# A change to a kernel

A Trainium2 kernel in raw Bass. Each change is traced through the code before it is run; then its result is given, and at the end why.

## The inputs

From the reference program:

~~~python
D_MODEL = 1024
BATCH = 1
SEQ = 256
DEPTH = 2
GRID_W = 64
CTX_LEN = 256
EPS = 1e-6
F32 = jnp.float32
SSD_HEADS = 8
SSD_HEAD_DIM = 64
SSD_INNER = SSD_HEADS * SSD_HEAD_DIM
SSD_GROUPS = 2
SSD_STATE = 128
SSD_CHUNK = 128
SSD_CONV = 3
SSD_GN = SSD_GROUPS * SSD_STATE
SSD_XB = SSD_INNER + SSD_GN
SSD_CONV_DIM = SSD_XB + SSD_GN
ATTN_HEADS = 8
ATTN_KV_HEADS = 2
ATTN_HEAD_DIM = 64
ATTN_Q_PER_KV = ATTN_HEADS // ATTN_KV_HEADS
ATTN_INNER = ATTN_HEADS * ATTN_HEAD_DIM
ATTN_KV_INNER = ATTN_KV_HEADS * ATTN_HEAD_DIM
ATTN_BLOCK = 128
ATTN_SCALE = ATTN_HEAD_DIM ** -0.5
ROPE_THETA = 10000.0
ROPE_AXIS_DIM = ATTN_HEAD_DIM // 2
HY_WIDTH = 512
HY_CONV = 3
HY_BANDS = 16
HY_EMB = 1 + 2 * HY_BANDS
HY_HIDDEN = 64
HY_FAST_DECAY_PCT = 0.3
HY_SLOW_DECAY_PCT = 1.5
HY_TARGET = 1e-2
D_MIX = SSD_INNER + ATTN_INNER + HY_WIDTH
D_FF = ((8 * D_MODEL // 3 + 255) // 256) * 256
N_MOD = 6
OFF_K = 0
OFF_V = OFF_K + ATTN_KV_INNER
OFF_XB = OFF_V + ATTN_KV_INNER
~~~

The reference program's inputs, by name, type and shape:

~~~text
x: float32 [1, 256, 1024]
c: float32 [1, 1024]
ctx: float32 [1, 256, 1024]
c_ctx: float32 [1024]
w_mod: float32 [2, 1024, 6144]
b_mod: float32 [2, 6144]
norm1_g: float32 [2, 1024]
w_in: float32 [2, 1024, 3856]
ssd_conv_w: float32 [2, 3, 1024]
ssd_conv_b: float32 [2, 1024]
ssd_a_log: float32 [2, 2, 8]
ssd_dt_bias: float32 [2, 2, 8]
ssd_d: float32 [2, 8]
ssd_norm_g: float32 [2, 512]
q_norm_g: float32 [2, 64]
k_norm_g: float32 [2, 64]
attn_norm_g: float32 [2, 512]
hy_conv_w: float32 [2, 3, 1536]
hy_conv_b: float32 [2, 1536]
hy_w1: float32 [2, 33, 64]
hy_b1: float32 [2, 64]
hy_freq: float32 [2, 64]
hy_w2: float32 [2, 64, 64]
hy_b2: float32 [2, 64]
hy_w3: float32 [2, 64, 1024]
hy_bias: float32 [2, 512]
hy_norm_g: float32 [2, 512]
w_out: float32 [2, 1536, 1024]
norm2_g: float32 [2, 1024]
w_gu: float32 [2, 1024, 5632]
w_down: float32 [2, 2816, 1024]
final_g: float32 [1024]
~~~

## The kernel

This version passes the check below. Parts that the changes do not touch are left out, as marked.

~~~python
import numpy as np
import concourse.bass as bass
from concourse import mybir
from contextlib import ExitStack
F32 = mybir.dt.float32
F32R = mybir.dt.float32r
ACT = mybir.ActivationFunctionType
ALU = mybir.AluOpType
AX_X = mybir.AxisListType.X
P = 128
D = 1024
L = 256
T = 2 * L
DEPTH = 2
KD = D // P
EPS = 1e-6
HEADS, HD = 8, 64
QKW = (HEADS + 2) * HD
GN = 256
NFREQ = 4
DFF = 2816
MODB = 6 * KD
CW = 256
OFF_K, OFF_XB, OFF_DT, OFF_C, OFF_Q, OFF_Z, OFF_HY = 0, 256, 1024, 1040, 1296, 1808, 2320
V_BMOD, V_N1, V_N2, V_SSDG, V_ATTG, V_HYG, V_SCB, V_HCB, V_FIN = 0, 48, 56, 64, 68, 72, 76, 84, 96
NA = 104
V_SCW, V_HCW, V_C, V_CC = NA, NA + 24, NA + 60, NA + 68
NB = 76
NV = NA + NB
W_IN = ([("xbc", OFF_XB + CW * i, i) for i in range(3)] + [("xbc", OFF_C, 3)]
# ... lines 31 to 33 left out
FFN = [(0, 6), (6, 5)]
STAGES = [("in", 15, 15), ("out", 8, 4), ("gu0", 12, 12), ("down0", 8, 4), ("gu1", 10, 10), ("down1", 8, 4)]
def plan():
    at, g, q = {}, 0, 0
    for l in range(DEPTH):
        for name, chunks, pairs in STAGES:
            at[l, name] = (g, q)
            g, q = g + chunks, q + pairs
    return at
PLAN = plan()
LAST_CHUNK = PLAN[DEPTH - 1, "down1"][0] + 7
HALF = 4 * CW
SMALL_LOADS = 18
CONV_CHUNKS = sum(kind in ("xbc", "hy") for kind, _, _ in W_IN)
CONV_BANK = (5, 6, 7, 0)
MODS = DEPTH * MODB // 2
MODS_BEFORE, MODS_IN, MODS_SSD, MODS_ATT = 9, 15, 8, 16
PV_BEFORE = (0, 8 * T // P)
def ffn_at(l, part):
    return l * sum(n for _, n in FFN) + sum(n for _, n in FFN[:part])
def constants():
# ... lines 55 to 80 left out
    row, col = np.repeat(np.arange(L // 64), 64).astype(f4), np.tile(np.arange(64), L // 64).astype(f4)
# ... lines 82 to 86 left out
def backbone(nc, x, c, ctx_in, c_ctx, w_mod, b_mod, norm1_g, w_in, ssd_conv_w, ssd_conv_b, ssd_a_log,
             ssd_dt_bias, ssd_d, ssd_norm_g, q_norm_g, k_norm_g, attn_norm_g, hy_conv_w, hy_conv_b,
             hy_w1, hy_b1, hy_freq, hy_w2, hy_b2, hy_w3, hy_bias, hy_norm_g, w_out, norm2_g, w_gu,
             w_down, final_g, k_sq, k_fwd, k_inv, k_feats, k_decay, k_rope, out):
    with ExitStack() as stack:
        base = (nc.sbuf_base + 63) // 64 * 64
        KB = 1024
        def at(name, kb, shape, dt=F32):
            return nc.alloc_sbuf_tensor_at(name, [P] + shape, dt, offset=base + int(kb * KB))
        def sem(name):
            return stack.enter_context(nc.semaphore(name))
        xT = at("xT", 0, [KD, T])
        h_hi, h_lo = at("h_hi", 16, [KD, T], F32R), at("h_lo", 32, [KD, T], F32R)
        f_hi, f_lo = at("f_hi", 48, [12, T], F32R), at("f_lo", 72, [12, T], F32R)
        w_raw = at("w_raw", 96, [2, 8 * CW])
        w_hi, w_lo = at("w_hi", 112, [2, 8 * CW], F32R), at("w_lo", 128, [2, 8 * CW], F32R)
        m_raw = at("m_raw", 144, [2, 8 * CW])
        qk = at("qk", 160, [4, QKW])
        v_nat = at("v_nat", 170, [4, 2 * HD])
        spec = at("spec", 172, [5, 512])
        csT = at("csT", 182, [T])
        gate = at("gate", 160, [2, T])
        hidden = at("hidden", 164, [2, T])
        c_sq = at("c_sq", 184, [6, P])
        c_fwd = at("c_fwd", 187, [2, 6 * P])
        c_inv = at("c_inv", 193, [NFREQ, L])
        c_rope = at("c_rope", 197, [2, 2, HD])
        vecT = at("vecT", 198, [DEPTH, NV])
        modv = at("modv", 199.5, [DEPTH, MODB, 2])
        amod = at("amod", 200.25, [DEPTH, 2, KD, 2])
        qkg = at("qkg", 200.5, [DEPTH, 2, HD])
        wdt, wdt_lo = at("wdt", 201.5, [8, 16]), at("wdt_lo", 201.5, [8, 16], F32R)
        wdt_hi = at("wdt_hi", 202, [8, 16], F32R)
        m_row = at("m_row", 202.5, [CW])
        bc16 = at("bc16", 203.5, [DEPTH, 3, 16])
        hyc, msel, eps1 = at("hyc", 203.875, [4]), at("msel", 203.90625, [2]), at("eps1", 203.9375, [1])
        cact = at("cact", 204, [KD, 32])
        dtr, dt, adt, cs, ncs, tot, etot = (
            at(n, 205 + 0.25 * i, [4, 16]) for i, n in enumerate(("dtr", "dt", "adt", "cs", "ncs", "tot", "etot")))
        dab, ecs = at("dab", 206.75, [4, 16]), at("ecs", 206.75, [4, 16])
        dmx, wst = at("dmx", 207, [4, 16]), at("wst", 207, [4, 16])
# ... lines 128 to 153 left out
        em = at("em", 40, [4, T])
# ... lines 155 to 165 left out
        ps = stack.enter_context(nc.psum_tensor("ps", [P, 8, 512], F32))
        MOD, STAT = 4, 5
        ident, ones, trif, trib = (c_sq[:, i, :] for i in range(4))
        w_full = [sem("w_full0"), sem("w_full1")]
        w_hi_done = sem("w_hi_done")
        w_lo_pool, w_lo_dve = sem("w_lo_pool"), sem("w_lo_dve")
        w_used = sem("w_used")
        pair_free = [sem("pair_free0"), sem("pair_free1")]
        m_full = [sem("m_full0"), sem("m_full1")]
        mod_done = sem("mod_done")
        consts_full, x_full, small_full, hyw_full = sem("consts_full"), sem("x_full"), sem("small_full"), sem("hyw_full")
        wdt_full, wdt_hi_done, wdt_split = sem("wdt_full"), sem("wdt_hi_done"), sem("wdt_split")
        out_stored = sem("out_stored")
        conv_init = sem("conv_init")
        ffn_hi, ffn_lo = sem("ffn_hi"), sem("ffn_lo")
        reached = {e: sem(f"{e}_reached") for e in ("pe", "act", "dve")}
        S = {name: sem(name) for name in (
            "x_transposed", "xT_ready", "vec_transposed", "cact_ready",
            "eps_ready", "cact_cleared", "msel_ready", "mod_rows_copied", "first_mods", "row_ready", "row_turned", "filt_psum", "spec_ready", "arg_ready", "sine_ready", "taps_ready", "spectra_psum",
            "squares", "square_summed", "rstd_ready", "hf_ready", "hm_ready", "h_hi_ready", "h_ready", "dt_psum", "dt_rows", "dt_turned",
            "dt_abs", "softplus_tail", "adt_ready", "cums_psum", "decays_arg", "xs_transposed", "xsn_ready",
            "bnat_ready", "g_cst_psum", "g_cst_ready", "cum_rows", "diff_ready", "decay_exp", "mt_ready",
            "y_head_done", "state_ready", "yoff_psum", "xw_ready", "state_psum", "yoff_read", "y_gated", "y_rms", "y_normed",
            "feat_psum", "f_hi_ready",
            "head_ss", "head_rms", "heads_ready", "heads_transposed", "qkT_ready", "scores", "row_max",
            "probs_ready", "probT_psum", "probT_ready", "pv_done", "o_ready", "o_rms", "o_normed",
            "vx_transposed", "vn_ready", "spec_psum", "yspec_ready", "conv_psum", "yhy_part",
            "hy_sq", "hy_summed", "hy_rms", "yhy_normed", "y_fin_ready", "y_fin_psum", "y_nat_ready",
            "dve_link", "act_link")}
        class Program:
            def __init__(self, eng, me):
                self.eng, self.me = eng, me
                self.made, self.seen, self.points = {}, {}, 0
            def sig(self, ins, name):
                self.made[name] = self.made.get(name, 0) + 1
                ins.then_inc(S[name], 1)
            def after(self, name, k=1):
                if k == 0:
                    return
                self.seen[name] = self.seen.get(name, 0) + k
                self.eng.wait_ge(S[name], self.seen[name])
            def own(self, name):
                self.eng.wait_ge(S[name], self.made[name])
            def link(self, ins):
                self.sig(ins, f"{self.me}_link")
            def settle(self):
                self.own(f"{self.me}_link")
            def chain(self, ins):
                self.link(ins)
                self.settle()
            def barrier(self):
                self.points += 1
                self.eng.drain().then_inc(reached[self.me], 1)
                for e in ("pe", "act", "dve"):
                    if e != self.me:
                        self.eng.wait_ge(reached[e], self.points)
        def tokens(l):
            return T if l == 0 else L
        def tile_orders(d):
            return (2, 3, 0, 1) if d == 0 else (3, 2, 1, 0)
        updates = [(d, s, tile_orders(d)[s], tile_orders(d)[s + 1]) for d in range(2) for s in range(3)]
        def per_head(src, t, d):
            return src[:, t, 8 * d:8 * d + 8].unsqueeze(2).to_broadcast([P, 8, HD])
        def heads(ap):
            return ap.rearrange("p (h d) -> p h d", d=HD)
        block = stack.enter_context(nc.Block())
        @block.sync
        def _(sp):
            sp.dma_start(x_nat[:, 0:2, :], x[0].rearrange("(t p) d -> p t d", p=P)).then_inc(x_full, 16)
            sp.dma_start(x_nat[:, 2:4, :], ctx_in[0].rearrange("(t p) d -> p t d", p=P)).then_inc(x_full, 16)
            for dst, src in ((c_sq, k_sq), (c_fwd, k_fwd), (c_inv, k_inv), (c_rope, k_rope)):
                sp.dma_start(dst[:], src).then_inc(consts_full, 16)
            def load_mod(m):
                if m >= 2:
                    sp.wait_ge(mod_done, m - 1)
                src = w_mod[m // 24].rearrange("(k p) n -> p k n", p=P)
                sp.dma_start(m_raw[:, m % 2, :].rearrange("p (k n) -> p k n", n=CW),
                             src[:, :, (m % 24) * CW:(m % 24 + 1) * CW]).then_inc(m_full[m % 2], 16)
            def load_w(g, src, nk, step=0):
                if g >= 2:
                    sp.wait_ge(w_lo_pool, step + (g - 1))
                    sp.wait_ge(w_lo_dve, step + (g - 1))
                sp.dma_start(w_raw[:, g % 2, 0:nk * CW].rearrange("p (k n) -> p k n", n=CW), src)\
                    .then_inc(w_full[g % 2], 16)
            def load_small(l):
                for dst, src in ((t_w1[0:33, :], hy_w1[l]), (t_w2[0:64, :], hy_w2[l]), (t_w3[0:64, :], hy_w3[l]),
                                 (hyc[0:64, 0:1], hy_b1[l].rearrange("(p o) -> p o", o=1)),
                                 (hyc[0:64, 1:2], hy_freq[l].rearrange("(p o) -> p o", o=1)),
                                 (hyc[0:64, 2:3], hy_b2[l].rearrange("(p o) -> p o", o=1)),
                                 (t_hyb[0:1, :], hy_bias[l].rearrange("(o n) -> o n", o=1)),
                                 (t_feats[0:33, :], k_feats), (t_decay[:], k_decay)):
                    sp.dma_start(dst, src).then_inc(hyw_full, 16)
                sp.dma_start(wdt[:], w_in[l].rearrange("(k p) n -> p k n", p=P)[:, :, OFF_DT:OFF_DT + 16])\
                    .then_inc(wdt_full, 16)
            def load_in(l, j):
                load_w(PLAN[l, "in"][0] + j, w_in[l].rearrange("(k p) n -> p k n", p=P)[:, :, W_IN[j][1]:W_IN[j][1] + CW], 8)
# ... lines 262 to 304 left out
        def _(pool):
            def split(g, step=0):
                pool.wait_ge(w_hi_done, step * 2 + (2 * g + 1))
                nc.gpsimd.tensor_tensor(w_lo[:, g % 2, 0:HALF], w_raw[:, g % 2, 0:HALF],
                                        w_hi[:, g % 2, 0:HALF].bitcast(F32), ALU.subtract).then_inc(w_lo_pool, 1)
            for l in range(DEPTH):
                pool.wait_ge(wdt_full, 16 * (l + 1))
                nc.gpsimd.tensor_copy(wdt_hi[:], wdt[:]).then_inc(wdt_hi_done, 1)
                pool.wait_ge(wdt_hi_done, l + 1)
                nc.gpsimd.tensor_tensor(wdt_lo[:], wdt[:], wdt_hi[:].bitcast(F32), ALU.subtract).then_inc(wdt_split, 1)
                g = PLAN[l, "in"][0]
                for j in range(len(W_IN)):
                    split(g + j)
                for stage, loops, body in (("out", 2, 4), ("gu0", 6, 2), ("down0", 2, 4), ("gu1", 5, 2), ("down1", 2, 4)):
                    g = PLAN[l, stage][0]
                    with pool.Fori(0, loops) as i:
                        for j in range(body):
                            split(g + j, i * body)
        @block.tensor
        def _(pe):
# ... lines 325 to 327 left out
            def mod_rows(m, bank=5):
                pe.wait_ge(m_full[m % 2], 16 * (m // 2 + 1))
                c0 = (m % 2) * CW
                for half in range(2):
                    for j in range(4):
                        k = 2 * j + half
                        last = mm(ps[32 * j:32 * j + 32, bank, c0:c0 + CW], cact[:, k, :],
                                  m_raw[:, m % 2, k * CW:(k + 1) * CW], start=(half == 0), stop=(half == 1))
                last.then_inc(mod_done, 1)
            def turn_row(m):
                p.after("row_ready")
                for j in range(2):
                    i = 2 * m + j
                    last = mm(ps[:, MOD, 2 * i:2 * i + 2], m_row[:, j * P:(j + 1) * P], msel[:], start=True, stop=True)
                p.sig(last, "row_turned")
            def product(g, q, first, final, nk, k0, n, hi, lo, step=0, half=0, token_tiles=None):
                pe.wait_ge(w_lo_pool, step + (g + 1))
                pe.wait_ge(w_lo_dve, step + (g + 1))
                if first and q >= 2:
                    pe.wait_ge(pair_free[q % 2], half + q // 2)
                b, s = 2 * (q % 2), g % 2
                if token_tiles is None:
                    for j in range(2):
                        o = ps[:, b + j, 0:n]
                        for k in range(nk):
# ... lines 353 to 355 left out
                            last = mm(o, w_lo[:, s, w], hi[:, k0 + k, 0:n], start=False, stop=final and k == nk - 1)
                else:
                    for t in range(token_tiles):
                        o = ps[:, b + t // 2, (t % 2) * CW:(t % 2 + 1) * CW]
                        tok = slice(t * P, (t + 1) * P)
                        for k in range(nk):
                            w = slice(k * CW, (k + 1) * CW)
                            mm(o, hi[:, k, tok], w_hi[:, s, w], start=(k == 0), stop=False)
                            mm(o, hi[:, k, tok], w_lo[:, s, w], start=False, stop=False)
                            last = mm(o, lo[:, k, tok], w_hi[:, s, w], start=False, stop=(k == nk - 1))
                last.then_inc(w_used, 1)
            def project(l, stage, nk, n):
                g0, q0 = PLAN[l, stage]
                with pe.Fori(0, 2) as i:
                    for j in range(4):
                        product(g0 + j, q0 + j // 2, j % 2 == 0, j % 2 == 1, nk, nk * (j % 2), n, f_hi, f_lo,
                                step=i * 4, half=i)
            def stats(n):
                for k in range(KD):
                    p.after("squares")
                    p.sig(mm(ps[:, STAT, 0:n], ones, sqr[:, k % 2, 0:n], start=(k == 0), stop=(k == KD - 1)), "square_summed")
            def to_features(nat, tiles):
                for f in range(4):
                    for t in range(tiles):
                        last = transpose(ps[:, f, t * P:(t + 1) * P], nat[:, t, f * P:(f + 1) * P], ident)
                    p.sig(last, "feat_psum")
            pe.wait_ge(consts_full, 64)
            pe.wait_ge(x_full, 32)
            for k in range(KD):
                if k >= 4:
                    p.after("xT_ready")
                for t in range(4):
                    last = transpose(ps[:, k % 4, t * P:(t + 1) * P], x_nat[:, t, k * P:(k + 1) * P], ident)
                p.sig(last, "x_transposed")
            for l in range(DEPTH):
                n = tokens(l)
                tiles = n // P
                pe.wait_ge(hyw_full, 16 * 9 * (l + 1))
                p.sig(mm(ps[0:64, 6, 0:L], t_w1[0:33, :], t_feats[0:33, :], start=True, stop=True), "filt_psum")
                stats(T)
                p.after("sine_ready")
                p.sig(mm(ps[0:64, 7, 0:L], t_w2[0:64, :], t_h[0:64, 0, :], start=True, stop=True), "filt_psum")
                if l == 0:
                    pe.wait_ge(small_full, 16 * SMALL_LOADS)
                    for i in range(DEPTH):
                        transpose(ps[:, 6, i * NV:i * NV + NA], stag[0:NA, i, 0, :], ident[0:NA, 0:NA])
                        last = transpose(ps[:, 6, i * NV + NA:(i + 1) * NV], stag[0:NB, i, 1, :], ident[0:NB, 0:NB])
                    p.sig(last, "vec_transposed")
                    p.after("cact_ready")
# ... lines 405 to 423 left out
                p.sig(last, "spectra_psum")
                pe.wait_ge(wdt_split, l + 1)
                p.after("spec_ready")
                for k in range(KD):
# ... lines 428 to 435 left out
                for j, (kind, col, idx) in enumerate(W_IN):
# ... lines 437 to 442 left out
                    if j == 0:
                        p.after("dt_rows")
                        for t in range(4):
                            last = transpose(ps[:, 7, t * 16:(t + 1) * 16], csT[0:16, t * P:(t + 1) * P], ident[0:16, 0:16])
                        p.sig(last, "dt_turned")
                if l == 0:
# ... lines 449 to 451 left out
                for t in range(4):
                    mm(ps[:, 6, t * 16:t * 16 + 8], trif, adt[:, t, 0:8], start=True, stop=True)
                    mm(ps[:, 6, t * 16 + 8:t * 16 + 16], trib, adt[:, t, 8:16], start=True, stop=True)
                    last = mm(ps[:, 6, 64 + t * 16:64 + t * 16 + 16], ones, adt[:, t, :], start=True, stop=True)
                p.sig(last, "cums_psum")
                for t in range(4):
                    for k in range(4):
                        transpose(ps[:, t, k * P:(k + 1) * P], xbc[:, k, t * P:(t + 1) * P], ident)
                    for k in range(2):
                        o = (t % 2) * GN + k * P
                        last = transpose(ps[:, 5 + 2 * (t // 2), o:o + P], xbc[:, 4 + k, t * P:(t + 1) * P], ident)
                    p.sig(last, "xs_transposed")
                p.after("xsn_ready", 4)
                for t in range(tiles):
                    for gr in range(2):
                        tok = slice(t * P, (t + 1) * P)
                        mm(ps[:, gr, tok], xbc[:, 4 + gr, tok], xbc[:, 6 + gr, tok], start=True, stop=True)
                p.after("bnat_ready")
                for t in range(tiles):
                    last = transpose(ps[0:16, 5, t * P:(t + 1) * P], cs[:, t, :], ident)
                p.sig(last, "g_cst_psum")
                p.after("g_cst_ready")
                for h in range(HEADS + 1):
                    if h > 0:
                        p.after("diff_ready")
                    if h < HEADS:
                        for d in range(2):
                            i = d * HEADS + h
                            last = mm(ps[:, 6 + d, 0:n], ident[0:16, i:i + 1].to_broadcast([16, P]), csT[0:16, 0:n],
                                      start=True, stop=True)
                        p.sig(last, "cum_rows")
                    if h > 0:
                        p.after("mt_ready")
                        hd = slice((h - 1) * HD, h * HD)
                        for t in range(tiles):
                            for d in range(2):
                                last = mm(ps[:, t, hd], mt[:, 2 * ((h - 1) % 2) + d, t * P:(t + 1) * P], xsn[:, t, hd],
                                          start=(d == 0), stop=(d == 1))
                        p.sig(last, "y_head_done")
                    if l == 0:
                        if h > 0:
                            turn_row(MODS_BEFORE + MODS_IN + h - 1)
                        if h < HEADS:
                            mod_rows(MODS_BEFORE + MODS_IN + h)
                def update_psum(u):
                    t = updates[u][2]
                    p.after("xw_ready")
                    for gr in range(2):
                        last = mm(ps[:, 5 + 2 * (u % 2), gr * 256:(gr + 1) * 256], bnat[:, t, gr * P:(gr + 1) * P],
                                  mt[:, u % 2, gr * 256:(gr + 1) * 256], start=True, stop=True)
                    p.sig(last, "state_psum")
                update_psum(0)
# ... lines 504 to 587 left out
                for part, (c0, cnt) in enumerate(FFN):
                    g0, q0 = PLAN[l, f"gu{part}"]
                    with pe.Fori(0, cnt) as i:
                        for j in range(2):
                            product(g0 + j, q0 + j, True, True, 8, 0, n, h_hi, h_lo, step=i * 2, half=i)
                    pe.wait_ge(ffn_lo, ffn_at(l, part) + cnt)
                    project(l, f"down{part}", cnt, n)
                p.barrier()
# ... lines 596 to 602 left out
        def _(act):
            A = nc.scalar.activation
# ... lines 605 to 620 left out
            for dst, src in loads:
                act.dma_start(dst, src).then_inc(small_full, 16)
            def norm(n, src):
                for k in range(KD):
                    if k >= 2:
                        p.after("square_summed")
                    p.sig(A(sqr[:, k % 2, 0:n], src[:, k, 0:n], ACT.Square), "squares")
                p.after("square_summed", 2)
                p.chain(A(lnt[:, 0:n], ps[:, STAT, 0:n], ACT.Ln, scale=1.0 / D, bias=eps1[:, 0:1]))
                p.sig(A(rstd[:, 0:n], lnt[:, 0:n], ACT.Exp, scale=-0.5), "rstd_ready")
# ... lines 631 to 644 left out
            def sine(i):
                p.after("arg_ready")
                p.sig(A(t_h[0:64, i, :], t_arg[0:64, :], ACT.Sin), "sine_ready")
            def round_features(l, blk0, gcol, n):
                for f in range(4):
                    p.after("feat_psum")
                    p.sig(A(f_hi[:, blk0 + f, 0:n], ps[:, f, 0:n], ACT.Identity, scale=vecT[:, l, gcol + f:gcol + f + 1]), "f_hi_ready")
            def token_rms(nat, scratch, tiles, name):
                for t in range(tiles):
                    p.chain(A(scratch, nat[:, t, :], ACT.Square, accum_out=st4[:, t:t + 1]))
                p.chain(A(st4[:, 0:tiles], st4[:, 0:tiles], ACT.Ln, scale=1.0 / 512, bias=eps1[:, 0:1]))
                p.sig(A(st4[:, 0:tiles], st4[:, 0:tiles], ACT.Exp, scale=-0.5), name)
            def copy_row(m):
                act.wait_ge(mod_done, m + 1)
                if m >= MODS_BEFORE:
                    p.after("row_turned")
                c0 = (m % 2) * CW
                p.sig(A(m_row[:], ps[:, 5, c0:c0 + CW], ACT.Copy), "row_ready")
            def round_w(g, step=0, half=0):
                act.wait_ge(w_full[g % 2], half * 16 + 16 * (g // 2 + 1))
                if g >= 2:
                    act.wait_ge(w_used, step + (g - 1))
                for a in (0, HALF):
                    A(w_hi[:, g % 2, a:a + HALF], w_raw[:, g % 2, a:a + HALF], ACT.Copy).then_inc(w_hi_done, 1)
            p.after("eps_ready")
            for k in range(KD):
                p.after("x_transposed")
                p.sig(A(xT[:, k, :], ps[:, k % 4, :], ACT.Copy), "xT_ready")
            for l in range(DEPTH):
# ... lines 674 to 700 left out
                for j, (kind, col, idx) in enumerate(W_IN):
# ... lines 702 to 706 left out
                    if kind in ("xbc", "hy"):
                        act.wait_ge(w_used, g + 1)
                        for jj in range(2):
# ... lines 710 to 717 left out
                            A(dst, ps[:, b + jj, 0:wide], ACT.Identity, scale=vecT[:, l, wc:wc + 1],
                              bias=vecT[:, l, bc:bc + 1]).then_inc(conv_init, 1)
                    if waiting is not None:
                        wq, wi, ww = waiting
                        act.wait_ge(pair_free[wq % 2], wq // 2 + 1)
                        p.link(A(xbc[:, 2 * wi:2 * wi + 2, 0:ww], xbc[:, 2 * wi:2 * wi + 2, 0:ww], ACT.Silu))
                    waiting = (q, idx, T if idx < 3 else n) if kind == "xbc" else None
                    if kind == "z":
                        act.wait_ge(w_used, g + 1)
                        for bb in range(tiles // 2):
                            last = A(zs[:, 2 * bb:2 * bb + 2, idx * CW:(idx + 1) * CW],
                                     ps[:, b + bb, :].rearrange("p (t n) -> p t n", t=2), ACT.Silu)
                        last.then_inc(pair_free[q % 2], 1)
                p.barrier()
                p.after("dt_abs")
                p.chain(A(dmx[:], dab[:], ACT.Exp, scale=-1.0))
                p.sig(A(dt[:], dmx[:], ACT.Ln, bias=1.0), "softplus_tail")
                for t in range(4):
                    p.after("xs_transposed")
                    p.sig(A(xsn[:, t, :], ps[:, t, :], ACT.Copy), "xsn_ready")
                p.after("decays_arg")
                A(wst[:], wst[:], ACT.Exp)
                A(ecs[:], cs[:], ACT.Exp)
                A(etot[:], tot[:], ACT.Exp)
                p.after("g_cst_psum")
                A(gT[:, :, 0:tiles, :], ps[:, 0:2, 0:n].rearrange("p g (t s) -> p g t s", s=P), ACT.Copy)
                p.sig(A(csT[0:16, 0:n], ps[0:16, 5, 0:n], ACT.Copy), "g_cst_ready")
                for h in range(HEADS):
                    p.after("diff_ready")
                    e = slice(2 * (h % 2), 2 * (h % 2) + 2)
                    p.sig(A(em[:, e, 0:n], em[:, e, 0:n], ACT.Exp), "decay_exp")
                    if l == 0:
                        copy_row(MODS_BEFORE + MODS_IN + h)
                p.after("y_gated")
                token_rms(ysum, em[:, 0, :], tiles, "y_rms")
                round_features(l, 0, V_SSDG, n)
                p.barrier()
                p.after("head_ss")
                p.chain(A(rs40[:], rs40[:], ACT.Ln, scale=1.0 / HD, bias=eps1[:, 0:1]))
                p.sig(A(rs40[:], rs40[:], ACT.Exp, scale=-0.5), "head_rms")
                for t in range(4):
                    p.after("heads_transposed")
                    if t < tiles:
                        A(qT[:, :, t * P:(t + 1) * P], ps[:, t % 2, :].rearrange("p (b n) -> p b n", b=4), ACT.Copy)
                    p.sig(A(kT[:, t * P:(t + 1) * P], ps[:, 2 + t % 2, 0:P], ACT.Copy), "qkT_ready")
                for i in range(8 * tiles):
                    t, u = i // 8, i % 8
                    keys = T if t < 2 else L
                    c8 = (t % 2) * 8 + u
                    p.after("row_max")
                    if i >= 2:
                        p.after("probT_psum")
                    if u == 0 and t >= 2:
                        p.after("o_ready")
                    p.sig(A(prob[:, i % 2, 0:keys], ps[:, i % 2, 0:keys], ACT.Exp, bias=sm[:, 0, c8:c8 + 1],
                            accum_out=sm[:, 1, c8:c8 + 1]), "probs_ready")
                    if l == 0 and i % 2 == 0:
# ... lines 775 to 795 left out
                def round_stage(stage):
                    g0 = PLAN[l, stage][0]
                    last = l == DEPTH - 1 and stage == "down1"
                    with act.Fori(0, 1 if last else 2) as i:
                        for j in range(4):
                            round_w(g0 + j + 2, i * 4, i * 2)
                    if last:
                        for j in range(4, 6):
                            round_w(g0 + j + 2)
# ... lines 805 to 808 left out
                for part, (c0, cnt) in enumerate(FFN):
                    g0, q0 = PLAN[l, f"gu{part}"]
                    bg = 2 * (q0 % 2)
                    with act.Fori(0, cnt) as i:
# ... lines 813 to 815 left out
                        act.wait_ge(pair_free[(q0 + 1) % 2], i + ((q0 + 1) // 2 + 1))
                        A(f_hi[:, bass.ds(i * 2, 2), 0:n], hidden[:, :, 0:n], ACT.Copy).then_inc(ffn_hi, 1)
                    round_stage(f"down{part}")
                p.barrier()
            norm(L, xT)
        @block.vector
        def _(dve):
            V = nc.vector
            TT, TS, STT = V.tensor_tensor, V.tensor_scalar, V.scalar_tensor_tensor
# ... lines 825 to 828 left out
                def rest(k):
                    p.after("h_hi_ready")
                    p.sig(TT(h_lo[:, k, 0:n], hm[:, k % 2, 0:n], h_hi[:, k, 0:n].bitcast(F32), ALU.subtract), "h_ready")
# ... lines 832 to 838 left out
            def split_w(g, step=0):
                dve.wait_ge(w_hi_done, step * 2 + (2 * g + 2))
                TT(w_lo[:, g % 2, HALF:2 * HALF], w_raw[:, g % 2, HALF:2 * HALF],
                   w_hi[:, g % 2, HALF:2 * HALF].bitcast(F32), ALU.subtract).then_inc(w_lo_dve, 1)
            def split_features(l, blk0, gcol, n):
                for f in range(4):
                    p.after("feat_psum")
                    p.after("f_hi_ready")
                    STT(out=f_lo[:, blk0 + f, 0:n], in0=ps[:, f, 0:n], scalar=vecT[:, l, gcol + f:gcol + f + 1],
                        in1=f_hi[:, blk0 + f, 0:n].bitcast(F32), op0=ALU.mult, op1=ALU.subtract)
            def read_mod(l, b0, b1):
                o = l * 2 * MODB
                src = ps[:, MOD, o:o + 2 * MODB].rearrange("p (b s) -> p b s", s=2)
                for s in range(2):
                    p.link(TT(modv[:, l, b0:b1, s], src[:, b0:b1, s], vecT[:, l, V_BMOD + b0:V_BMOD + b1], ALU.add))
                p.settle()
            def scale_mod(l, which):
                for s in range(2):
                    p.link(STT(out=amod[:, l, which, :, s], in0=modv[:, l, 24 * which + 8:24 * which + 16, s], scalar=1.0,
                               in1=vecT[:, l, V_N1 + 8 * which:V_N1 + 8 * which + 8], op0=ALU.add, op1=ALU.mult))
                p.settle()
            def residual(l, stage, gate_blk, n):
                g0, q0 = PLAN[l, stage]
                def two_pairs(i, splits):
                    for pr in range(2):
                        q = q0 + pr
                        b = 2 * (q % 2)
                        if splits > 2 * pr:
                            split_w(g0 + 2 * pr + 2, i * 4)
                        dve.wait_ge(w_used, i * 4 + (g0 + 2 * pr + 2))
                        for jj in range(2):
                            blk = 2 * pr + jj
# ... lines 871 to 885 left out
            def argument(l, i):
                p.after("filt_psum")
                if i == 1:
                    dve.wait_ge(S["sine_ready"], 2 * l + 1)
                p.chain(TS(t_arg[0:64, :], ps[0:64, 6 + i, 0:L], hyc[0:64, 2 * i:2 * i + 1], hyc[0:64, 1:2], ALU.add, ALU.mult))
                p.chain(TS(t_k[0:64, :], t_arg[0:64, :], 0.15915494309189535, 12582912.0, ALU.mult, ALU.add))
                p.chain(TS(t_k[0:64, :], t_k[0:64, :], 12582912.0, None, ALU.subtract))
                for part in (6.28125, 1.9350051879882812e-03, 3.0199159819567e-07):
                    p.chain(STT(out=t_arg[0:64, :], in0=t_k[0:64, :], scalar=-part, in1=t_arg[0:64, :], op0=ALU.mult, op1=ALU.add))
                p.sig(TS(t_arg[0:64, :], t_arg[0:64, :], 3.1415925, -3.1415925, ALU.min, ALU.max), "arg_ready")
            for l in range(DEPTH):
                n = tokens(l)
                tiles = n // P
                argument(l, 0)
                if l == 0:
                    argument(l, 1)
                    p.after("cact_ready")
                    p.link(TS(bc16[:, :, 1, :], bc16[:, :, 1, :], -1.0, None, ALU.mult))
                    p.link(TS(qkg[:, :, 0, :], qkg[:, :, 0, :], HD ** -0.5, None, ALU.mult))
                    p.settle()
                    dve.wait_ge(consts_full, 64)
                    p.sig(V.tensor_reduce(out=msel[:], in_=ident.rearrange("p (j c) -> p c j", c=32)[:, 0:2, :], op=ALU.add, axis=AX_X), "msel_ready")
                    p.after("first_mods")
                    read_mod(0, 0, 16)
                    scale_mod(0, 0)
                    split_w(0)
                    split_w(1)
                    normed(T, 0, 2)
                else:
                    read_mod(1, 0, MODB)
                    scale_mod(1, 0)
                    scale_mod(1, 1)
                    normed(T, 0, 2)
                    argument(l, 1)
                p.after("filt_psum")
                for t in range(2):
                    for j in range(2):
                        p.link(TT(t_filt[:, t, j * 512:(j + 1) * 512], ps[:, 2 * t + j, :], t_decay[:, t, :], ALU.mult))
                p.settle()
                p.chain(V.memset(t_filt[0:1, 0, 512:1024], 0.0))
                p.link(TT(t_sum[:], t_filt[:, :, 0:512], t_filt[:, :, 512:1024], ALU.add))
                p.link(TT(t_diff[:], t_filt[:, :, 0:512], t_filt[:, :, 512:1024], ALU.subtract))
                p.settle()
                p.sig(TT(t_sum[0:1, 0, :], t_sum[0:1, 0, :], t_hyb[0:1, :], ALU.add), "taps_ready")
                p.own("taps_ready")
                normed(T, 2, 6)
                p.after("spectra_psum")
# ... lines 933 to 942 left out
                for j, (kind, col, idx) in enumerate(W_IN):
# ... lines 944 to 946 left out
                    if kind in ("xbc", "hy"):
# ... lines 948 to 955 left out
                        for d3, p3, w0, w2 in cols:
                            blocks += 1
                            dve.wait_ge(conv_init, blocks)
                            p.link(STT(out=d3[:, :, 1:L], in0=p3[:, :, 0:L - 1], scalar=vecT[:, l, w0:w0 + 1],
                                       in1=d3[:, :, 1:L], op0=ALU.mult, op1=ALU.add))
# ... lines 961 to 965 left out
                        if kind == "hy" and 2 <= idx < 4:
                            dve.wait_ge(pair_free[q % 2], q // 2 + 1)
                            s = slice(2 * (idx - 2), 2 * (idx - 2) + 2)
                            TT(hyv[:, s, 0:n], hyv[:, s, 0:n], x1[:, s, 0:n], ALU.mult)
                    elif kind in ("kv", "q"):
                        dve.wait_ge(w_used, g + 1)
                        for bb in range(2 if kind == "kv" else tiles // 2):
                            src = ps[:, b + bb, :].rearrange("p (t n) -> p t n", t=2)
# ... lines 974 to 977 left out
                            else:
                                ins = V.tensor_copy(qk[:, tt, idx * CW:(idx + 1) * CW], src)
                        ins.then_inc(pair_free[q % 2], 1)
                p.barrier()
                p.sig(STT(out=dab[:], in0=dtr[:], scalar=-1.0, in1=dtr[:], op0=ALU.mult, op1=ALU.max), "dt_abs")
                p.chain(TS(dtr[:], dtr[:], 0.0, None, ALU.max))
                p.after("softplus_tail")
                p.chain(TT(dt[:], dt[:], dtr[:], ALU.add))
                p.sig(TT(adt[:], dt[:], bc16[:, l, 1:2, :].to_broadcast([P, 4, 16]), ALU.mult), "adt_ready")
                p.after("cums_psum")
                sums = ps[:, 6, 0:P].rearrange("p (a t i) -> p a t i", a=2, i=16)
                p.link(V.tensor_copy(cs[:], sums[:, 0]))
                p.link(V.tensor_copy(tot[:], sums[:, 1]))
                p.settle()
                p.link(TS(ncs[:], cs[:], -1.0, None, ALU.mult))
                p.sig(TT(wst[:], tot[:], cs[:], ALU.subtract), "decays_arg")
                p.after("xs_transposed", 4)
                V.tensor_copy(bnat[:, 0:2, :], ps[:, 5, :].rearrange("p (t n) -> p t n", t=2))
                p.sig(V.tensor_copy(bnat[:, 2:4, :], ps[:, 7, :].rearrange("p (t n) -> p t n", t=2)), "bnat_ready")
                p.after("g_cst_ready")
                p.link(TT(wst[:], wst[:], dt[:], ALU.mult))
                p.settle()
                for h in range(HEADS + 1):
                    if h > 0:
                        hh = h - 1
                        p.after("decay_exp")
                        if hh >= 2:
                            p.after("y_head_done")
                        for d in range(2):
                            for t in range(tiles):
                                ins = STT(out=mt[:, 2 * (hh % 2) + d, t * P:(t + 1) * P],
                                          in0=em[:, 2 * (hh % 2) + d, t * P:(t + 1) * P],
                                          scalar=dt[:, t, d * 8 + hh:d * 8 + hh + 1], in1=gT[:, hh // 4, t, :],
                                          op0=ALU.mult, op1=ALU.mult)
                        p.sig(ins, "mt_ready")
                    if h < HEADS:
                        p.after("cum_rows")
                        if h >= 2:
                            p.own("mt_ready")
                        for d in range(2):
                            for t in range(tiles):
                                ins = STT(out=em[:, 2 * (h % 2) + d, t * P:(t + 1) * P], in0=ps[:, 6 + d, t * P:(t + 1) * P],
                                          scalar=ncs[:, t, d * 8 + h:d * 8 + h + 1], in1=c_sq[:, 4 + d, :],
                                          op0=ALU.add, op1=ALU.add)
                        p.sig(ins, "diff_ready")
                p.after("y_head_done", 2)
                for t in range(tiles):
                    p.chain(TT(heads(ysum[:, t, :]), heads(xsn[:, t, :]),
                               bc16[:, l, 2, 0:8].unsqueeze(2).to_broadcast([P, 8, HD]), ALU.mult))
                    p.link(TT(ysum[:, t, :], ysum[:, t, :], ps[:, t, :], ALU.add))
                p.settle()
                def weigh(u):
                    d, s, t, _ = updates[u]
                    p.sig(TT(heads(mt[:, u % 2, :]), heads(xsn[:, t, :]), per_head(wst, t, d), ALU.mult), "xw_ready")
                def add_state(u):
                    d, t = updates[u][0], updates[u][3]
                    if t < tiles:
                        p.after("yoff_psum")
                        p.sig(TT(heads(yo[:]), heads(ps[:, 6, :]), per_head(ecs, t, d), ALU.mult), "yoff_read")
                        p.own("yoff_read")
                        p.chain(TT(ysum[:, t, :], ysum[:, t, :], yo[:], ALU.add))
                weigh(0)
                weigh(1)
                for u, (d, s, t, _) in enumerate(updates):
                    new, old = mt[:, 2 + u % 2, :], mt[:, 3 - u % 2, :]
                    if s > 0:
                        p.own("state_ready")
                        p.chain(TT(heads(new), heads(old), per_head(etot, t, d), ALU.mult))
                    p.after("state_psum")
# ... lines 1047 to 1109 left out
                for i in range(8 * tiles + 2):
# ... lines 1111 to 1122 left out
                    if i >= 9 and (i - 1) % 8 == 0 or i == 8 * tiles + 1:
                        t = (i - 2) // 8 if i == 8 * tiles + 1 else (i - 9) // 8
                        if i == 8 * tiles + 1 or t < tiles - 1:
                            dve.wait_ge(S["pv_done"], PV_BEFORE[l] + 8 * (t + 1))
                            dve.wait_ge(S["probs_ready"], PV_BEFORE[l] + 8 * (t + 1))
                            s8 = slice((t % 2) * 8, (t % 2) * 8 + 8)
                            p.chain(V.reciprocal(sm[:, 2, s8], sm[:, 1, s8]))
# ... lines 1130 to 1178 left out
                for part, (c0, cnt) in enumerate(FFN):
# ... lines 1180 to 1182 left out
                    with dve.Fori(0, cnt) as i:
                        split_w(g0 + 2, i * 2)
                        dve.wait_ge(pair_free[q0 % 2], i + (q0 // 2 + 1))
                        dve.wait_ge(w_used, i * 2 + (g0 + 2))
                        TT(hidden[:, :, 0:n], gate[:, :, 0:n], ps[:, bu:bu + 2, 0:n], ALU.mult).then_inc(pair_free[(q0 + 1) % 2], 1)
                        split_w(g0 + 3, i * 2)
                        dve.wait_ge(pair_free[(q0 + 1) % 2], i + ((q0 + 1) // 2 + 1))
                        dve.wait_ge(ffn_hi, i + (f0 + 1))
                        TT(f_lo[:, bass.ds(i * 2, 2), 0:n], hidden[:, :, 0:n],
                           f_hi[:, bass.ds(i * 2, 2), 0:n].bitcast(F32), ALU.subtract).then_inc(ffn_lo, 1)
                        dve.wait_ge(ffn_lo, i + (f0 + 1))
                    residual(l, f"down{part}", 40, n)
                p.barrier()
# ... lines 1196 to 1204 left out
_INS = ["x", "c", "ctx", "c_ctx", "w_mod", "b_mod", "norm1_g", "w_in", "ssd_conv_w", "ssd_conv_b", "ssd_a_log",
# ... lines 1206 to 1208 left out
_CONSTS = ["sq", "fwd", "inv", "feats", "decay", "rope"]
def kernel(**inputs):
# ... lines 1211 to 1215 left out
    for name, a in [(n, inputs[n]) for n in _INS] + [(f"const_{n}", tables[n].astype(np.float32)) for n in _CONSTS]:
        a = np.ascontiguousarray(a)
        arrays[f"in_{name}_dram"] = a
        args.append(nc.dram_tensor(f"in_{name}_dram", a.shape, mybir.dt.from_np(a.dtype), kind="ExternalInput").ap())
    args.append(nc.dram_tensor("out_0_dram", (1, L, D), F32, kind="ExternalOutput").ap())
# ... lines 1221 to 1224 left out
~~~

## The check

Each version is built for the chip and then run in the instruction-level simulator with its race detector on. The run must end, and the outputs must be finite and agree with the reference within bounds. A version can fail by a data race, a semaphore race, a deadlock, NaN or inf, wrong values, a read of memory that it has not written, or a refusal by the build. The simulator fills memory that was never written with NaN and refuses most reads of bytes that still belong to an earlier tile. The race detector takes semaphore waits and drains, with what follows from them, as order. Queue order serves between TensorE's matmuls and transposes, except in the row-tile case below; on another engine it does not order a compute instruction's write after an earlier compute instruction's read, whatever the distance. It also counts as data races, when nothing orders them, two engines on one PSUM bank and 32-partition quadrant, reads included; two matmuls from different row tiles of one tiling mode into one bank and quadrant; and two Pool instructions in which different Q7 cores both read or both write the same 16 partitions, the cores being counted from each operand's start partition. A wait on an engine's compute instruction covers its earlier compute instructions. Most reads of SBUF or PSUM bytes last written under another tensor's name are refused, padding included.

## Change 1, to the kernel above

~~~diff
--- before.py
+++ after.py
@@ -4,6 +4,7 @@
 from contextlib import ExitStack
 F32 = mybir.dt.float32
 F32R = mybir.dt.float32r
+BF16 = mybir.dt.bfloat16
 ACT = mybir.ActivationFunctionType
 ALU = mybir.AluOpType
 AX_X = mybir.AxisListType.X
@@ -107,7 +108,9 @@
         csT = at("csT", 182, [T])
         gate = at("gate", 160, [2, T])
         hidden = at("hidden", 164, [2, T])
-        c_sq = at("c_sq", 184, [6, P])
+        c_sq = at("c_sq", 184, [4, P])
+        maskb, identb = at("maskb", 186, [2, P], BF16), at("identb", 186.5, [P], BF16)
+        t_mask = at("t_mask", 78, [2, P])
         c_fwd = at("c_fwd", 187, [2, 6 * P])
         c_inv = at("c_inv", 193, [NFREQ, L])
         c_rope = at("c_rope", 197, [2, 2, HD])
@@ -184,7 +187,7 @@
             "eps_ready", "cact_cleared", "msel_ready", "mod_rows_copied", "first_mods", "row_ready", "row_turned", "filt_psum", "spec_ready", "arg_ready", "sine_ready", "taps_ready", "spectra_psum",
             "squares", "square_summed", "rstd_ready", "hf_ready", "hm_ready", "h_hi_ready", "h_ready", "dt_psum", "dt_rows", "dt_turned",
             "dt_abs", "softplus_tail", "adt_ready", "cums_psum", "decays_arg", "xs_transposed", "xsn_ready",
-            "bnat_ready", "g_cst_psum", "g_cst_ready", "cum_rows", "diff_ready", "decay_exp", "mt_ready",
+            "bnat_ready", "g_cst_psum", "g_cst_ready", "cum_rows", "decay_exp", "mt_ready",
             "y_head_done", "state_ready", "yoff_psum", "xw_ready", "state_psum", "yoff_read", "y_gated", "y_rms", "y_normed",
             "feat_psum", "f_hi_ready",
             "head_ss", "head_rms", "heads_ready", "heads_transposed", "qkT_ready", "scores", "row_max",
@@ -233,7 +236,7 @@
         def _(sp):
             sp.dma_start(x_nat[:, 0:2, :], x[0].rearrange("(t p) d -> p t d", p=P)).then_inc(x_full, 16)
             sp.dma_start(x_nat[:, 2:4, :], ctx_in[0].rearrange("(t p) d -> p t d", p=P)).then_inc(x_full, 16)
-            for dst, src in ((c_sq, k_sq), (c_fwd, k_fwd), (c_inv, k_inv), (c_rope, k_rope)):
+            for dst, src in ((c_sq, k_sq[:, 0:4, :]), (t_mask, k_sq[:, 4:6, :]), (c_fwd, k_fwd), (c_inv, k_inv), (c_rope, k_rope)):
                 sp.dma_start(dst[:], src).then_inc(consts_full, 16)
             def load_mod(m):
                 if m >= 2:
@@ -379,7 +382,7 @@
                     for t in range(tiles):
                         last = transpose(ps[:, f, t * P:(t + 1) * P], nat[:, t, f * P:(f + 1) * P], ident)
                     p.sig(last, "feat_psum")
-            pe.wait_ge(consts_full, 64)
+            pe.wait_ge(consts_full, 80)
             pe.wait_ge(x_full, 32)
             for k in range(KD):
                 if k >= 4:
@@ -468,18 +471,26 @@
                         mm(ps[:, gr, tok], xbc[:, 4 + gr, tok], xbc[:, 6 + gr, tok], start=True, stop=True)
                 p.after("bnat_ready")
                 for t in range(tiles):
-                    last = transpose(ps[0:16, 5, t * P:(t + 1) * P], cs[:, t, :], ident)
+                    for d, tri in ((0, trif), (1, trib)):
+                        last = mm(ps[32 * d:32 * d + 8, 5, t * P:(t + 1) * P], adt[:, t, 8 * d:8 * d + 8], tri, start=True, stop=True)
                 p.sig(last, "g_cst_psum")
                 p.after("g_cst_ready")
+                def cum_rows(h):
+                    for d in range(2):
+                        if h > 0:
+                            p.after("decay_exp")
+                        i = 32 * d + h
+                        mm(ps[:, 6 + d, 0:n], ident[32 * d:32 * d + 8, i:i + 1].to_broadcast([8, P]),
+                           csT[32 * d:32 * d + 8, 0:n], start=True, stop=False)
+                    for d in range(2):
+                        last = mm(ps[:, 6 + d, 0:n].rearrange("p (t s) -> p t s", s=P), identb[:],
+                                  maskb[:, d:d + 1, :].to_broadcast([P, tiles, P]), start=False, stop=True)
+                        p.sig(last, "cum_rows")
                 for h in range(HEADS + 1):
-                    if h > 0:
-                        p.after("diff_ready")
                     if h < HEADS:
-                        for d in range(2):
-                            i = d * HEADS + h
-                            last = mm(ps[:, 6 + d, 0:n], ident[0:16, i:i + 1].to_broadcast([16, P]), csT[0:16, 0:n],
-                                      start=True, stop=True)
-                        p.sig(last, "cum_rows")
+                        cum_rows(h)
+                    else:
+                        p.after("decay_exp", 2)
                     if h > 0:
                         p.after("mt_ready")
                         hd = slice((h - 1) * HD, h * HD)
@@ -741,11 +752,17 @@
                 A(etot[:], tot[:], ACT.Exp)
                 p.after("g_cst_psum")
                 A(gT[:, :, 0:tiles, :], ps[:, 0:2, 0:n].rearrange("p g (t s) -> p g t s", s=P), ACT.Copy)
-                p.sig(A(csT[0:16, 0:n], ps[0:16, 5, 0:n], ACT.Copy), "g_cst_ready")
+                A(csT[0:8, 0:n], ps[0:8, 5, 0:n], ACT.Copy)
+                p.sig(A(csT[32:40, 0:n], ps[32:40, 5, 0:n], ACT.Copy), "g_cst_ready")
                 for h in range(HEADS):
-                    p.after("diff_ready")
-                    e = slice(2 * (h % 2), 2 * (h % 2) + 2)
-                    p.sig(A(em[:, e, 0:n], em[:, e, 0:n], ACT.Exp), "decay_exp")
+                    if h >= 2:
+                        p.after("mt_ready")
+                    for d in range(2):
+                        p.after("cum_rows")
+                        for t in range(tiles):
+                            ins = A(em[:, 2 * (h % 2) + d, t * P:(t + 1) * P], ps[:, 6 + d, t * P:(t + 1) * P], ACT.Exp,
+                                    bias=ncs[:, t, d * 8 + h:d * 8 + h + 1])
+                        p.sig(ins, "decay_exp")
                     if l == 0:
                         copy_row(MODS_BEFORE + MODS_IN + h)
                 p.after("y_gated")
@@ -903,7 +920,10 @@
                     p.link(TS(bc16[:, :, 1, :], bc16[:, :, 1, :], -1.0, None, ALU.mult))
                     p.link(TS(qkg[:, :, 0, :], qkg[:, :, 0, :], HD ** -0.5, None, ALU.mult))
                     p.settle()
-                    dve.wait_ge(consts_full, 64)
+                    dve.wait_ge(consts_full, 80)
+                    p.link(V.tensor_copy(maskb[:], t_mask[:]))
+                    p.link(V.tensor_copy(identb[:], ident))
+                    p.settle()
                     p.sig(V.tensor_reduce(out=msel[:], in_=ident.rearrange("p (j c) -> p c j", c=32)[:, 0:2, :], op=ALU.add, axis=AX_X), "msel_ready")
                     p.after("first_mods")
                     read_mod(0, 0, 16)
@@ -1000,7 +1020,7 @@
                 for h in range(HEADS + 1):
                     if h > 0:
                         hh = h - 1
-                        p.after("decay_exp")
+                        p.after("decay_exp", 2)
                         if hh >= 2:
                             p.after("y_head_done")
                         for d in range(2):
@@ -1010,16 +1030,6 @@
                                           scalar=dt[:, t, d * 8 + hh:d * 8 + hh + 1], in1=gT[:, hh // 4, t, :],
                                           op0=ALU.mult, op1=ALU.mult)
                         p.sig(ins, "mt_ready")
-                    if h < HEADS:
-                        p.after("cum_rows")
-                        if h >= 2:
-                            p.own("mt_ready")
-                        for d in range(2):
-                            for t in range(tiles):
-                                ins = STT(out=em[:, 2 * (h % 2) + d, t * P:(t + 1) * P], in0=ps[:, 6 + d, t * P:(t + 1) * P],
-                                          scalar=ncs[:, t, d * 8 + h:d * 8 + h + 1], in1=c_sq[:, 4 + d, :],
-                                          op0=ALU.add, op1=ALU.add)
-                        p.sig(ins, "diff_ready")
                 p.after("y_head_done", 2)
                 for t in range(tiles):
                     p.chain(TT(heads(ysum[:, t, :]), heads(xsn[:, t, :]),
~~~

### Trace

1. Hunks in order.
 - Imports: adds BF16.
 - Memory: `c_sq` shrinks to [4,P] at 184; new `maskb` at 186, `identb` at 186.5, `t_mask` at 78.
 - Semaphores: `diff_ready` is dropped.
 - SP: `k_sq` loads as two DMAs, five on `consts_full`.
 - PE: waits 80; bank 5 takes direct `adt` by triangle matmuls at partitions 0-7 and 32-39 instead of transposes of `cs`; `cum_rows(h)` builds banks 6 and 7 as two-matmul groups, one signal per d.
 - ACT: two csT copies; exp reads PSUM with bias `ncs`, two `decay_exp` per head; a new `mt_ready` wait.
 - DVE: waits 80, casts `maskb` and `identb`, takes `decay_exp` by two, loses the `em` block.

2. Space. `c_sq` is 4·128·4 = 2048 B, 184 to 186. `maskb` is 2·128·2 = 512 B, ending at 186.5; `identb` is 256 B, ending at 186.75; `c_fwd` starts at 187. No overlap. `t_mask` is 1 KiB, 78 to 79, inside `f_lo` (72 to 96). The other temporaries are placed in left-out lines, so whether an early load shares 78 cannot be settled. Among printed names only `f_lo` covers it, first written by DVE's `split_features`, long after DVE's own `p.settle()`.

3. Does every start-up reader have its constants? Five DMAs give 80; PE and DVE both wait for 80, so neither can pass on a mixed subset. ACT's opening lines are left out. `maskb` and `identb` are written by DVE and settled, then `msel_ready` follows, and later DVE signals such as `bnat_ready` that PE awaits cover them before `cum_rows`. Written under their own names.

4. Bank 5 matmuls. `mm(ps[32 * d:32 * d + 8, 5, ...], adt[:, t, 8 * d:8 * d + 8], tri, ...)` gives adt.T @ tri, shape [8,128]. The old `cs` was tri.T @ adt, so this is its transpose, value for value up to rounding. K=128, so there is one row tile; the outputs start at 0 and 32, legal column tiles. Each matmul has start=True and nothing accumulates, so the bit clearing over a bank and quadrant that the Trainium skill's PSUM page describes does no harm. `adt` was already read by the cums matmuls earlier on PE. Bank 5's DVE read is ordered by `p.after("bnat_ready")`.

5. csT. ACT waits `g_cst_psum`, copies 0:8 and 32:40, and signals on the second; that signal covers the first copy and gT. Rows 8 to 31 may hold old data. Does anything read them? `csT[32 * d:32 * d + 8, 0:n]` reads eight rows only. The selector is `ident[32d:32d+8, 32d+h]`, one at row 32d+h, which is head h of direction d. Earlier PE reads of csT[0:16] lie before the barrier.

6. Accumulation. For h=0: bank 6 start, bank 7 start, then bank 6 mask with start=False, bank 7 mask. The two groups are in different banks, so neither start clears the other's bits; the first matmul has M=128 and covers all four quadrants. n=512 fills one bank at l=0; 256 at l=1, with tiles=2. identity.T @ mask is the mask. Both mask operands are bf16 and PSUM is fp32. The mask values are in the left-out constants: a large finite negative survives bf16, while an infinity would give 0·inf; not decidable from the printed lines.

7. Row tiles. d=0 uses rows 0-31 into bank 6 only; d=1 uses rows 32-63 into bank 7 only. Is bank 7 reached by two row tiles of the same mode? The dt transposes from csT[0:16] write bank 7 from row tile 0, but a barrier and later waits lie between. The mask matmul has K=128, another tiling mode, so the check's row-tile clause does not name that pair. Queue order holds for it unless the detector counts a 32-row tile against a full one as "across row tiles"; the Trainium skill puts the hazard between row tiles of a mode. This stays a small residue.

8. Counts per layer. `cum_rows`: PE signals 2·8 = 16; ACT awaits 16. `decay_exp`: ACT signals 16; PE awaits 2 for each of h=1..7 plus 2 at h=8, that is 16; DVE awaits 2·8 = 16. `mt_ready`: DVE signals 8, PE awaits 8, but ACT awaits only for h=2..7, that is 6.

9. That last count disagrees across layers. `after` adds to `seen`: at l=0 ACT waits for 1 to 6. At l=1, h=2 waits for 7 where the hh=0 signal of that layer is 9; layer 0 already reached 8. So the wait passes at once and does not protect em slot 0. Can ACT overwrite em slot 0 at h=2 while DVE still reads it for hh=0? ACT also needs `cum_rows` of head 2. PE issues `cum_rows(2)` in iteration 2, after iteration 1's `p.after("mt_ready")`, and PE's count is exact: 9 at that point. So DVE's hh=0 reads, PE's wait, the mask matmul and ACT's wait form a chain. Middle trip h=4: cum_rows(4) follows PE's wait for hh=2. Last h=7: follows hh=5. The stale wait is redundant, and being too low it cannot hang. At l=0 it is exact.

10. PSUM reuse. PE rewrites bank 6 for h=1 after decay_exp 1, ACT's d=0 read of head 0; bank 7 after 2. ACT reading bank 6 while PE writes the bank 7 mask uses different banks. The first bank 6 write follows DVE's cs and tot reads, and bank 7 the bnat copy, both through `bnat_ready`. After the loop `p.after("decay_exp", 2)` precedes update_psum's use of bank 7. DVE no longer touches 6 and 7 in the loop.

11. Moved reads on ACT. `ncs` is written before DVE's `decays_arg` signal, which ACT awaits. em's first ACT write follows the barrier that ends h_lo's use. token_rms's em scratch follows `y_gated`, after DVE's last em read. Each partition of every used em slice is written before DVE reads it. ACT may read PSUM with a [P,1] bias.

12. Deadlock, l=0. PE iteration h: cum_rows(h) needs exps(h-1); then mt_ready(h-1), turn_row needs copy_row(h-1), then mod_rows(h). ACT: exps(h), then copy_row(h), which needs mod_rows(h) and the previous turn. DVE mt(hh) needs exps(hh) and y_head_done(hh-2). At h=1: exps(0), copy_row(0) after mod_rows(0), mt(0), y, turn, mod_rows(1), exps(1), copy_row(1). No cycle; h=8 only drains.

13. Values. exp(cs_row − cs_col + mask) matches the old sum; only rounding order differs.

14. Weighing. No certain fault appears in the printed lines. Residues: the bytes at 78, the mask constant and the row-32 tile. The riskiest new access is ACT's em write in layer 1, closed by PE's `p.after("mt_ready")` ahead of the next `cum_rows(h)`. The forecast is a pass.

Verdict before the run: it passes the check (chance of passing: 77 in 100).

### Result

The version passed the check. It also gave the right result on a Trainium2 chip.

## Why change 1 passed

A near version failed with a data race:

~~~text
PsumBankConflict: PSUM bank conflict (core 0): Activation READ(ps) and the earlier PE WRITE(ps) both use PSUM bank 6, partitions 0-31, and nothing orders them: the earlier instruction is PE instruction #4793 and engine Activation is only synchronized with PE instructions through #4791.
Prior Instruction I-5080 :  PE Matmult wait:S[decay_exp]>=15 out=[dt.float32@ps_set+3072:[[4096, 128], [1, 256]]] in=[dt.float32@csT_61_set:[[512, 8], [1, 256]], dt.float32@c_sq_64_set+1:[[512, 8], [0, 128]]] start_tensor_calc=True stop_tensor_calc=False tile_size=(32, 128) tile_position=(0, 0) 
[cut]
~~~

From that version to this one:

~~~diff
--- before.py
+++ after.py
@@ -490,4 +490,6 @@
                     if h < HEADS:
                         cum_rows(h)
+                    else:
+                        p.after("decay_exp", 2)
                     if h > 0:
                         p.after("mt_ready")
~~~

The weak place is the reuse of PSUM bank 6. In `cum_rows(h)`, PE writes the rows of head h there, and ACT now reads them directly in its Exp. Before head h+1 is written, PE must wait for that read, and `after` adds each wait to a total that runs across both layers.

ACT signals `decay_exp` twice per head, 16 per layer. PE takes 2 for each of h=1..7, which is 14, and `else: p.after("decay_exp", 2)` at h=8 makes it 16. Layer 1's first wait is therefore for 17, head 0's d=0 read in that layer.

The near version lacks that branch. Its layer 0 ends at 14, so layer 1's first wait is the printed `S[decay_exp]>=15`, on a matmul 256 columns wide. Layer 0 had already reached 16, so the wait orders nothing. PE #4793 may write bank 6 while ACT, synchronized only through #4791 (by the issue order, the d=0 mask matmul of head 0), still reads it.

The deciding rule is in the code: `after` counts cumulatively. That the overlap is an error comes from the message, and the Trainium skill's PSUM page agrees. In the kernel before the change DVE read the bank, and PE took `diff_ready` once for each of h=1..8, matching its 8 signals.

The trace in hindsight. The forecast was right. Step 8 decided it: its count of 16 against 16 for `decay_exp`, including "plus 2 at h=8", is exactly what the near version breaks. Step 9 showed the same effect of a short count for ACT's `mt_ready` (6 of 8) and correctly closed it through PE's exact wait.

One slip, in step 10: "After the loop `p.after("decay_exp", 2)`". The line stands inside the loop, in the `else` branch at h=8, ahead of the last y matmuls. The step also gave it only the role of protecting `update_psum`, not of keeping layer 1's count.

Steps 2 and 6 rested on left-out lines. The passing run and the chip's right result settle the bytes at 78 and the mask constant for this kernel; the check's pass also settles step 7's row-tile doubt there.

To carry over. When a change moves the last reader of a PSUM bank to another engine inside a loop that runs once per layer, count signals against waits per layer, the last trip included. With cumulative waits, a shortfall on the last trip can stay hidden until the next layer, where it shows as a wait that is already met.
